# A change to a kernel

A Trainium2 kernel in raw Bass. Each change is traced through the code before it is run; then its result is given, and at the end why.

## The inputs

From the reference program:

~~~python
D_MODEL = 1024
BATCH = 1
SEQ = 512
DEPTH = 2
CHUNK = 64
Q_BLOCK = 128
HEAD_DIM = 64
ROPE_THETA = 10000.0
NORM_EPS = 1e-6
SB_HEADS = 8
SB_WIDTH = SB_HEADS * HEAD_DIM
SW_HEADS = 8
SW_KV_HEADS = 2
SW_WINDOW = 128
SW_WINDOW_CHUNKS = SW_WINDOW // CHUNK
SW_WIDTH = SW_HEADS * HEAD_DIM
SW_KV_WIDTH = SW_KV_HEADS * HEAD_DIM
DF_HEADS = 4
DF_WIDTH = DF_HEADS * 2 * HEAD_DIM
N_BRANCH = 3
IN_SPLIT_WIDTHS = (SB_WIDTH, SB_WIDTH, SB_WIDTH, SB_WIDTH,
                   SW_WIDTH, SW_KV_WIDTH, SW_KV_WIDTH, SW_WIDTH,
                   DF_WIDTH, DF_WIDTH, DF_WIDTH, DF_WIDTH,
                   N_BRANCH * D_MODEL)
IN_WIDTH = sum(IN_SPLIT_WIDTHS)
kernel_name = "hybrid_stickbreak_swa_sink_diffattn_adaln"
_drawn_inputs = setup_inputs
def setup_inputs(seed: int = 0) -> dict:
    key = jax.random.key(seed)
    ks = jax.random.split(key, 20)
    def nrm(k, shape, std):
        return jax.random.normal(k, shape, jnp.float32) * std
    return {
        "x": nrm(ks[0], (BATCH, SEQ, D_MODEL), 1.0),
        "c": nrm(ks[1], (BATCH, D_MODEL), 1.0),
        "norm_gain": 1.0 + nrm(ks[2], (DEPTH, D_MODEL), 0.01),
        "w_ada": nrm(ks[3], (DEPTH, D_MODEL, 3 * D_MODEL), 0.5 * D_MODEL ** -0.5),
        "b_ada": nrm(ks[4], (DEPTH, 3 * D_MODEL), 0.02),
        "w_in": nrm(ks[5], (DEPTH, D_MODEL, IN_WIDTH), D_MODEL ** -0.5),
        "sinks": nrm(ks[6], (DEPTH, SW_HEADS), 0.5),
        "lambda_q1": nrm(ks[7], (DEPTH, HEAD_DIM), 0.1),
        "lambda_k1": nrm(ks[8], (DEPTH, HEAD_DIM), 0.1),
        "lambda_q2": nrm(ks[9], (DEPTH, HEAD_DIM), 0.1),
        "lambda_k2": nrm(ks[10], (DEPTH, HEAD_DIM), 0.1),
        "df_subln_gain": 1.0 + nrm(ks[11], (DEPTH, 2 * HEAD_DIM), 0.01),
        "w_sb_out": nrm(ks[12], (DEPTH, SB_WIDTH, D_MODEL), SB_WIDTH ** -0.5),
        "w_sw_out": nrm(ks[13], (DEPTH, SW_WIDTH, D_MODEL), SW_WIDTH ** -0.5),
        "w_df_out": nrm(ks[14], (DEPTH, DF_WIDTH, D_MODEL), DF_WIDTH ** -0.5),
        "w_out": nrm(ks[15], (DEPTH, D_MODEL, D_MODEL), D_MODEL ** -0.5),
        "final_gain": 1.0 + nrm(ks[16], (D_MODEL,), 0.01),
    }
def setup_inputs(seed=0):
    import zlib
    import numpy as np
    out = dict(_drawn_inputs(seed))
    spreads = {}
    factors = {'norm_gain': 8.0,
     'b_ada': 3.63,
     'sinks': 8.0,
     'lambda_q1': 8.0,
     'lambda_k1': 8.0,
     'lambda_q2': 8.0,
     'lambda_k2': 8.0,
     'df_subln_gain': 8.0,
     'final_gain': 5.725}
    for name, (base, spread) in spreads.items():
        noise = np.random.default_rng([zlib.crc32(name.encode()), seed]).standard_normal(out[name].shape)
        drawn = base * np.exp(spread * noise) if base else spread * noise
        out[name] = __import__('jax').numpy.asarray(drawn.astype(out[name].dtype))
    for name, factor in factors.items():
        out[name] = (out[name] * factor).astype(out[name].dtype)
    return out
~~~

## The kernel

This version passes the check below. Parts that the changes do not touch are left out, as marked.

~~~python
import math
from contextlib import ExitStack
import numpy as np
import concourse.bass as bass
from concourse import mybir
F32 = mybir.dt.float32
F32R = mybir.dt.float32r
ALU = mybir.AluOpType
ACT = mybir.ActivationFunctionType
AX = mybir.AxisListType
P = 128
D = 1024
S = 512
DEPTH = 2
HD = 64
EPS = 1e-6
KT = D // P
QB = S // P
BW = 512
BKT = BW // P
CW = 256
SCALE = HD ** -0.5
CLIP = 30.0
# ... lines 24 to 28 left out
SB, DF, SW = 0, 1, 2
# ... lines 30 to 47 left out
    for br in range(3):
        columns(("z", br), Z_COL[br], 2)
        tiles[-4:] = [("z", 4 * br + i) + t[2:] for i, t in enumerate(tiles[-4:])]
        for half in range(2):
# ... lines 52 to 59 left out
CHUNKS, TILES = plan_chunks_and_tiles()
# ... lines 61 to 71 left out
BATCHES = ([(SB, j, i) for j in range(4) for i in range(QB)] + [(DF, j, i) for j in range(4) for i in range(QB)]
           + [(SW, g, i) for g in range(2) for i in range(QB)])
NB = len(BATCHES)
SCORE_SLOTS = (list(range(10, 26)) + list(range(26, 38)) + list(range(42, 46)) + [50, 51, 53, 54, 56, 57, 62, 64])
SCORES_AT = {s: b for b, s in enumerate(SCORE_SLOTS)}
MIX_AT = {s + 3: b for b, s in enumerate(SCORE_SLOTS)}
# ... lines 78 to 80 left out
FILLS_OF = {SB: 2, DF: 1, SW: 2}
# ... lines 82 to 104 left out
TURN, PIECE = plan_turns()
NTURN, NPIECE = len(TURN), len(PIECE)
TURNS_BEFORE = 2
ROPES = [t for t, x in enumerate(TILES) if x[0] in ("swq", "swk", "dfq", "dfk")]
COPIES = [t for t, x in enumerate(TILES) if x[0] in ("swq", "swk", "swv", "dfq", "dfk")]
SIGMOIDS = [t for t, x in enumerate(TILES) if x[0] in ("z", "g")]
TMP_USE = {t: u for u, t in enumerate(COPIES + SIGMOIDS)}
# ... lines 112 to 117 left out
SIG_NO = {t: n for n, t in enumerate(SIGMOIDS)}
def program(nc, x, c, norm_gain, w_ada, b_ada, w_in, sinks, lambda_q1, lambda_k1, lambda_q2, lambda_k2,
# ... lines 120 to 124 left out
    with ctx:
# ... lines 126 to 134 left out
        def sem(name):
            return ctx.enter_context(nc.semaphore(name))
# ... lines 137 to 141 left out
        xm = sb("xm", [P, KT, S])
        off_sbq = place[0]
        sbq = sb("sbq", [P, 4, S])
# ... lines 145 to 147 left out
        sbv = sb("sbv", [P, QB, BW])
        off_swq = place[0]
        swq = sb("swq", [P, 4, S])
        swk = sb("swk", [P, 2, S])
        swv = sb("swv", [P, QB, P])
        dfq = sb("dfq", [P, 4, S])
        dfk = sb("dfk", [P, 4, S])
        dfv = sb("dfv", [P, QB, BW])
        tmp = sb("tmp", [P, 2, S])
        off_swapped = place[0]
        swapped = sb("swapped", [P, 2, S])
# ... lines 159 to 164 left out
        rstd = sb("rstd", [P, S])
# ... lines 166 to 168 left out
        cols = sb("cols", [P, 88])
# ... lines 170 to 172 left out
        lam_in = sb("lam_in", [P, DEPTH, 4, HD], at=off_swapped)
        lam_w = sb("lam_w", [P, DEPTH, 2, HD])
        lam_s = sb("lam_s", [P, DEPTH, 2, 2])
# ... lines 176 to 187 left out
        out_rows = sb("out_rows", [P, QB, D], at=off_sbk)
# ... lines 189 to 194 left out
        c_row, ng_row, ba_row, sg_row, fg_row = 0, 8, 8 + 8 * DEPTH, 8 + 32 * DEPTH, 8 + 33 * DEPTH
        n_rows = fg_row + 8
        proj = [pb(f"proj{i}", [P, S]) for i in range(2)]
        score = [pb(f"score{i}", [P, 2, S]) for i in range(2)]
        turned = pb("turned", [P, S])
        mixed = pb("mixed", [P, S])
        raw_in = [sem(f"raw_in{i}") for i in range(2)]
        w_hi_done, w_lo_done = sem("w_hi_done"), sem("w_lo_done")
        table_in, x_in, rows_in, small_in = sem("table_in"), sem("x_in"), sem("rows_in"), sem("small_in")
        ones_set, x_turned = sem("ones_set"), sem("x_turned")
        c_exp, c_step, lam_step, lam_exp = sem("c_exp"), sem("c_step"), sem("lam_step"), sem("lam_exp")
# ... lines 206 to 210 left out
        mod_done, gate_done, gs_done, lc_done = sem("mod_done"), sem("gate_done"), sem("gs_done"), sem("lc_done")
        a_scaled, a_full, a_hi_done, a_lo_done = sem("a_scaled"), sem("a_full"), sem("a_hi_done"), sem("a_lo_done")
        m_hi_done, m_lo_done = sem("m_hi_done"), sem("m_lo_done")
        proj_done, tmp_in = sem("proj_done"), sem("tmp_in")
        swap_in = [sem(f"swap_in{i}") for i in range(2)]
        rope_cos, rope_sin, rope_done, k_twice = sem("rope_cos"), sem("rope_sin"), sem("rope_done"), sem("k_twice")
        sbq_done, sbk_done, v_done = sem("sbq_done"), sem("sbk_done"), sem("v_done")
        scores_done = sem("scores_done")
        sb_weights, df_weights, sw_weights = sem("sb_weights"), sem("df_weights"), sem("sw_weights")
        turn_done, turn_free, piece_used = sem("turn_done"), sem("turn_free"), sem("piece_used")
        mix_done, mix_kept = sem("mix_done"), sem("mix_kept")
        sb_clip, sb_exp, sb_log, sb_soft, sb_cut = (sem("sb_clip"), sem("sb_exp"), sem("sb_log"), sem("sb_soft"),
                                                    sem("sb_cut"))
        sb_scan, sb_arg, sb_cap = sem("sb_scan"), sem("sb_arg"), sem("sb_cap")
        df_mask, df_max, df_neg, df_exp = sem("df_mask"), sem("df_max"), sem("df_neg"), sem("df_exp")
        df_rec, df_lam, df_part = sem("df_rec"), sem("df_lam"), sem("df_part")
        sw_mask, sw_max, sw_neg, sw_gap = sem("sw_mask"), sem("sw_max"), sem("sw_neg"), sem("sw_gap")
# ... lines 228 to 241 stand in the diff
            kind, i, _, _ = TILES[t]
            return {
                "sbq": lambda: (sbq_done, L * 4 + i + 1),
                "sbk": lambda: (sbk_done, L * 4 + i + 1),
                "sbv": lambda: (v_done, L * 8 + i + 1),
                "dfv": lambda: (v_done, L * 8 + 4 + i + 1),
# ... lines 248 to 254 stand in the diff
            kind, i, _, _ = TILES[t]
            if kind == "swv":
                return turn_done, turn_no(L, "swv") + 1
            if kind == "z":
                return y_lo_done, L * 12 + i + 1
            if kind == "g":
                return g_done, L * 24 + i + 1
            return rope_done, L * len(ROPES) + ROPE_NO[t] + 1
        def scores_read(L, b):
            if BATCHES[b][0] == SB:
                return sb_arg, L * 16 + b + 1
            if BATCHES[b][0] == DF:
# ... lines 267 to 276 left out
        def _(sp):
# ... lines 278 to 286 left out
            def load_chunk(L, ch):
                what, at, width = CHUNKS[ch]
# ... lines 289 to 323 left out
            with sp.Fori(0, DEPTH) as L:
# ... lines 325 to 327 left out
                for n in range(KT):
                    sp.wait_ge(x_new, (L + 1) * KT)
                    sp.dma_start(x_kept[n], xm[:, n, :]).then_inc(x_out, 16)
                for ch in range(2, NC + 1):
                    if ch == NC - 2:
                        for n in range(KT):
                            sp.wait_ge(x_out, (L + 1) * 16 * KT)
                            sp.wait_ge(m_lo_done, L * KT + n + 1)
                            sp.dma_start(xm[:, n, :], x_kept[n]).then_inc(x_back[n], 16)
                    sp.wait_ge(w_lo_done, L * NC + ch - 1)
                    if ch < NC:
                        load_chunk(L, ch)
                    else:
                        load_chunk((L + 1) % DEPTH, 0)
                    for t in range(FIRST_TILE[ch - 2], LAST_TILE[ch - 2] + 1):
                        around_tile(L, t)
# ... lines 344 to 353 stand in the diff
                for i, v in enumerate((lambda_q1, lambda_k1, lambda_q2, lambda_k2)):
                    pool.dma_start(lam_in[:, l, i, :], v[l].partition_broadcast(P)).then_inc(small_in, 16)
                pool.dma_start(sink_in[:, l, :], sinks[l].partition_broadcast(P)).then_inc(small_in, 16)
                pool.dma_start(li_in[:, l, :], layer_table[l].partition_broadcast(P)).then_inc(small_in, 16)
            def add_squares(Lp):
                for n in range(1, KT - 1):
# ... lines 360 to 362 left out
                    nc.gpsimd.tensor_tensor(wts[:, 0, 1, :], wts[:, 0, 0, :] if n == 1 else wts[:, 0, 1, :],
                                            wts[:, n % 2, 0, :], ALU.add).then_inc(sq_sum, 1)
            def rope(L, t):
# ... lines 366 to 368 left out
                nc.gpsimd.tensor_tensor(tmp[:, s, :], tmp[:, s, :], cos, ALU.mult).then_inc(rope_cos, 1)
                nc.gpsimd.tensor_tensor(swapped[:, s, :], swapped[:, s, :], sin, ALU.mult).then_inc(rope_sin, 1)
# ... lines 371 to 380 left out
            def ada_piece(L, e):
# ... lines 382 to 387 left out
                nc.gpsimd.tensor_tensor(v[:, 0:4], v[:, 0:4], v[:, 4:8], ALU.add).then_inc(ada_part, 1)
                pool.wait_ge(ada_part, 2 * m - 1)
                nc.gpsimd.tensor_tensor(v[:, 0:2], v[:, 0:2], v[:, 2:4], ALU.add).then_inc(ada_part, 1)
# ... lines 391 to 393 left out
                nc.gpsimd.tensor_tensor(ada_acc[:], v[:, 0, :], v[:, 1, :], ALU.add).then_inc(ada_sum, 1)
            pool.wait_ge(c_step, 3)
            add_squares(0)
            with pool.Fori(0, DEPTH) as L:
                for k in range(KT):
                    pool.wait_ge(a_hi_done, L * KT + k + 1)
# ... lines 400 to 410 stand in the diff
                        nc.gpsimd.tensor_tensor(y_lo[:, z % 4, :], tmp[:, s, :], y_hi[:, z % 4, :].bitcast(F32),
                                                ALU.subtract).then_inc(y_lo_done, 1)
                    if t + 2 in ADA_AT:
# ... lines 414 to 416 left out
                    for n in M_SPLITS.get(t - 1, ()):
                        pool.wait_ge(m_hi_done, L * KT + n + 1)
                        nc.gpsimd.tensor_tensor(a_lo[:, n, :], xm[:, n, :], a_hi[:, n, :].bitcast(F32),
                                                ALU.subtract).then_inc(m_lo_done, 1)
                add_squares(L + 1)
        @block.tensor
        def _(pe):
            def sum_squares(Lp, first=False):
                pe.wait_ge(sq_sum, Lp * 6 + 6)
                if not first:
                    pe.wait_ge(mix_kept, Lp * NB)
# ... lines 428 to 437 left out
            for k in range(KT):
                if k >= 2:
                    pe.wait_ge(x_new, k - 1)
                for m in range(QB):
                    last = nc.tensor.transpose(proj[k % 2][:, m * P:(m + 1) * P], x_rows[:, m, k * P:(k + 1) * P],
# ... lines 443 to 445 left out
            for k in range(KT):
                pe.wait_ge(ada_first_in[k % 4], 16 * (k // 4 + 1))
                for n in range(4):
                    last = nc.tensor.matmul(score[n // 2][0:1, n % 2, :], ccol[:, 2, k:k + 1],
# ... lines 450 to 455 left out
            for n in range(16):
                if n % 8 == 0:
                    pe.wait_ge(ada_row_kept[n // 8], 1)
                last = nc.tensor.matmul(turned[:, n:n + 1], ada_row[0:1, n * P:(n + 1) * P], ones[0:1, 0:1],
                                        start=True, stop=True)
            last.then_inc(turn_done, 1)
            def first_tiles(L):
                pe.wait_ge(w_lo_done, L * NC + 1)
                pe.wait_ge(x_new, (L + 1) * KT)
                W = [w[:, 0].rearrange("p (k n) -> p k n", k=KT) for w in (w_hi, w_lo)]
                for k in range(KT):
                    pe.wait_ge(a_lo_done, L * KT + k + 1)
                    for t in range(2):
                        for term in range(3):
                            last = nc.tensor.matmul(proj[t][:], W[(0, 0, 1)[term]][:, k, t * P:(t + 1) * P],
# ... lines 471 to 474 left out
            def tile_quarter(L, t, quarter):
# ... lines 476 to 480 left out
                if kind in ("sbv", "dfv"):
                    W = [w[:, ch % 2].rearrange("p (k n) -> p k n", k=KT) for w in (w_hi, w_lo)]
                    for n in range(12 * quarter, 12 * quarter + 12):
# ... lines 484 to 486 left out
                        last = nc.tensor.matmul(bank[:, m * CW:(m + 1) * CW], act[:, k, tok:tok + P],
                                                W[(0, 1, 0)[term]][:, k, :], start=(n % 24 == 0), stop=(n % 24 == 23))
                else:
                    kts = BKT if kind == "o" else KT
                    width = CHUNKS[ch][2] if kind != "o" else 512
                    W = [w[:, ch % 2, 0:kts * width].rearrange("p (k n) -> p k n", k=kts) for w in (w_hi, w_lo)]
                    R = (y_hi, y_lo) if kind == "o" else (a_hi, a_lo)
                    per = 3 * kts // 4
                    for n in range(per * quarter, per * quarter + per):
# ... lines 496 to 500 left out
                        last = nc.tensor.matmul(bank[:], W[(0, 0, 1)[term]][:, k, part * P:(part + 1) * P],
# ... lines 502 to 505 left out
            def scores(L, b):
# ... lines 507 to 519 left out
                for half in range(2):
                    h = slice(HD * half, HD * half + HD)
                    if br == SW:
                        lo = P if i == 0 else HD
                        for pair in range(2):
                            last = nc.tensor.matmul(out_[:, half, 256 * pair + lo:256 * pair + 256],
                                                    swq[h, 2 * j + pair, q0:q0 + P],
                                                    swk[h, j, q0 - P + lo:q0 + P], start=True, stop=True)
                    else:
                        q, k = (sbq, sbk) if br == SB else (dfq, dfk)
                        last = nc.tensor.matmul(out_[:, half, 0:n], q[h, j, q0:q0 + P], k[h, j, 0:n],
                                                start=True, stop=True)
                last.then_inc(scores_done, 1)
            def turn_weights(L, b, f):
                br, j, i = BATCHES[b]
                W = wts[:, b % 2]
# ... lines 536 to 538 left out
                if br == SW:
                    blocks = [W[:, half, 256 * f + P * kk:256 * f + P * kk + P]
                              for half in range(2) for kk in range(2) if i or kk]
                else:
                    blocks = [W[:, f, P * m:P * m + P] for m in range(i + 1)]
                for n, blk in enumerate(blocks):
                    last = nc.tensor.transpose(turned[:, n * P:(n + 1) * P], blk, ident)
                last.then_inc(turn_done, 1)
            def mix(L, b, f):
                br, j, i = BATCHES[b]
# ... lines 549 to 557 stand in the diff
                        pe.wait_ge(v_done, L * 8 + 4 + 2 * (j // 2) + 2)
                if br == SW:
                    kks = (0, 1) if i else (1,)
# ... lines 561 to 576 stand in the diff
                first_tiles(L)
                for t in range(2, NT):
                    b = MIX_AT.get(t)
                    fills = FILLS_OF[BATCHES[b][0]] if b is not None else 0
# ... lines 581 to 593 left out
                    if t == SWV_AT:
# ... lines 595 to 597 left out
                        for m in range(QB):
                            last = nc.tensor.transpose(turned[:, m * P:(m + 1) * P],
# ... lines 600 to 615 left out
            for n in range(KT):
# ... lines 617 to 619 left out
                for m in range(QB):
                    last = nc.tensor.transpose(proj[n % 2][:, m * P:(m + 1) * P], tmp[:, n % 2, m * P:(m + 1) * P],
                                               ident)
                last.then_inc(f_turned, 1)
        @block.scalar
        def _(act):
            def square(Lp, n):
                act.wait_ge(x_new, Lp * KT + n + 1)
                if n >= 2:
                    act.wait_ge(sq_sum, Lp * 6 + max(n - 2, 1))
                nc.scalar.activation(wts[:, n % 2, 0, :], xm[:, n, :], ACT.Square).then_inc(sq_done, 1)
            def rms(Lp):
                act.wait_ge(sq_total, Lp + 1)
                nc.scalar.activation(rstd[:], mixed[:], ACT.Ln, bias=eps, scale=1.0 / D).then_inc(ms_log, 1)
                act.wait_ge(ms_log, Lp + 1)
                nc.scalar.activation(rstd[:], rstd[:], ACT.Exp, scale=-0.5).then_inc(rstd_done, 1)
            eps = EPS
# ... lines 637 to 646 stand in the diff
                if ch >= 2:
                    act.wait_ge(proj_done, L * NT + LAST_TILE[ch - 2] + 1)
                w = KT * P if ch % NC >= NC - 2 else KT * CW
                nc.scalar.copy(w_hi[:, ch % 2, 0:w], w_raw[:, ch % 2, 0:w]).then_inc(w_hi_done, 1)
            act.wait_ge(raw_in[0], 16)
            nc.scalar.copy(w_hi[:, 0], w_raw[:, 0]).then_inc(w_hi_done, 1)
            act.wait_ge(ada_used, KT)
            nc.scalar.copy(ada_row[0:1, 0:D].rearrange("p (a n) -> p a n", a=2), score[0][0:1]
                           ).then_inc(ada_row_kept[0], 1)
            def weights_out(L, b):
                n, W = (BATCHES[b][2] + 1) * P, wts[:, b % 2]
                act.wait_ge(sb_cap, L * 16 + b + 1)
                nc.scalar.activation(W[:, :, 0:n], W[:, :, 0:n], ACT.Exp).then_inc(sb_weights, 1)
            def sigmoid(L, t):
# ... lines 661 to 675 stand in the diff
                if br == SB:
                    act.wait_ge(sb_clip, L * 16 + b + 1)
                    nc.scalar.activation(wk1[:, :, 0:n], wk1[:, :, 0:n], ACT.Exp).then_inc(sb_exp, 1)
                else:
                    act.wait_ge(df_neg, L * 16 + b - 16 + 1)
                    act.wait_ge(*weights_ready(L, b - 1))
                    for half in range(2):
                        last = nc.scalar.activation(wk1[:, half, 0:n], score[b % 2][:, half, 0:n], ACT.Exp,
                                                    bias=stat[:, b % 2, 1, half:half + 1],
                                                    accum_out=stat[:, b % 2, 2, half:half + 1])
                        last.then_inc(df_exp, 1)
# ... lines 687 to 690 left out
            def sw_exponentials(L, b):
                br, j, q = BATCHES[b]
                e, W, lo = b - 32, wts[:, b % 2], HD if q else P
                act.wait_ge(sw_neg, L * 8 + e + 1)
                act.wait_ge(turn_done, turn_no(L, ("mix", b - 2, FILLS_OF[BATCHES[b - 2][0]] - 1)) + 1)
                for hh in range(4):
                    half, pair = hh % 2, hh // 2
                    last = nc.scalar.activation(W[:, half, 256 * pair + lo:256 * pair + 256],
                                                score[b % 2][:, half, 256 * pair + lo:256 * pair + 256],
                                                ACT.Exp, bias=stat[:, b % 2, 1, hh:hh + 1],
                                                accum_out=stat[:, b % 2, 2, hh:hh + 1])
                    last.then_inc(sw_exp, 1)
                act.wait_ge(sw_gap, L * 8 + e + 1)
                nc.scalar.activation(stat[:, b % 2, 4, :], stat[:, b % 2, 3, :], ACT.Exp).then_inc(sw_sink, 1)
            def piece(L, b, f):
                br, j, q = BATCHES[b]
                g = PIECE[(b, f)]
                n = (4 if q else 2) * P if br == SW else (q + 1) * P
                if g >= 2:
                    act.wait_ge(piece_used, L * NPIECE + g - 1)
                act.wait_ge(turn_done, turn_no(L, ("mix", b, f)) + 1)
                nc.scalar.copy(wT[:, g % 2, 0:n], turned[:, 0:n]).then_inc(turn_free, 1)
            with act.Fori(0, DEPTH) as L:
                for k in range(KT):
                    act.wait_ge(a_full, L * KT + k + 1)
                    nc.scalar.copy(a_hi[:, k, :], wts[:, k % 2, 1, :]).then_inc(a_hi_done, 1)
                for t, (kind, i, ch, part) in enumerate(TILES):
                    b, mb = SCORES_AT.get(t - 1), MIX_AT.get(t)
                    br = BATCHES[b][0] if b is not None else None
                    fills = FILLS_OF[BATCHES[mb][0]] if mb is not None else 0
                    if t - 2 in SCORES_AT and BATCHES[SCORES_AT[t - 2]][0] == SB:
                        weights_out(L, SCORES_AT[t - 2])
                    if br in (SB, DF):
                        exponentials(L, b)
                    if fills:
                        piece(L, mb, 0)
                    if t - 1 in SIG_NO:
                        sigmoid(L, t - 1)
                    if br == SB:
                        logarithms(L, b)
                    if fills == 2:
                        piece(L, mb, 1)
                    if br == SW:
# ... lines 734 to 736 left out
                    if t + 1 in NORM_AT:
                        j = NORM_AT[t + 1]
                        act.wait_ge(mix_kept, L * NB + 32)
# ... lines 740 to 757 left out
                    if t in COPY_NO:
# ... lines 759 to 762 left out
                        nc.scalar.mul(tmp[:, u % 2, :], bank[:], SCALE if kind in ("swq", "dfq") else 1.0
                                      ).then_inc(tmp_in, 1)
                    elif kind == "sbq":
                        act.wait_ge(proj_done, L * NT + t + 1)
                        nc.scalar.mul(sbq[:, i, :], bank[:], SCALE).then_inc(sbq_done, 1)
                    elif kind == "w" and i:
                        square(L + 1, i - 1)
                    for n in M_SPLITS.get(t, ()):
                        act.wait_ge(proj_done, L * NT + slot_of("g", 23) + 1)
                        act.wait_ge(merged, L * 16 + 8 + n + 1)
# ... lines 773 to 788 stand in the diff
            nc.vector.reciprocal(ccol[:, 0, :], ccol[:, 1, :]).then_inc(c_step, 1)
            dve.wait_ge(c_step, 2)
# ... lines 791 to 796 stand in the diff
            dve.wait_ge(lam_step, 3)
            nc.vector.tensor_tensor(layer_cols[:, :, 0:1], lam_s[:, :, 0, 0:1], li_in[:, :, 0:1], ALU.subtract
                                    ).then_inc(lam_step, 1)
# ... lines 800 to 809 stand in the diff
            dve.wait_ge(ada_used, KT)
            nc.vector.tensor_copy(ada_row[0:1, D:2 * D].rearrange("p (a n) -> p a n", a=2), score[1][0:1]
                                  ).then_inc(ada_row_kept[1], 1)
            dve.wait_ge(turn_done, 2)
            nc.vector.tensor_copy(mod_next[:, 0:16], turned[:, 0:16]).then_inc(turn_free, 1)
            def split_lo(L, ch):
                dve.wait_ge(w_hi_done, L * NC + ch + 1)
                w = KT * P if ch % NC >= NC - 2 else KT * CW
                nc.vector.tensor_tensor(w_lo[:, ch % 2, 0:w], w_raw[:, ch % 2, 0:w], w_hi[:, ch % 2, 0:w].bitcast(F32),
                                        ALU.subtract).then_inc(w_lo_done, 1)
            def soften(L, b):
                br, j, q = BATCHES[b]
# ... lines 822 to 862 left out
            def softmax_with_sink(L, b):
# ... lines 864 to 869 left out
                nc.vector.tensor_tensor(st[:, 5, :], st[:, 2, :], st[:, 4, :], ALU.add).then_inc(sw_sum, 1)
# ... lines 871 to 873 left out
                nc.vector.tensor_tensor(four(W, lo), four(W, lo),
                                        by_head(st[:, 0, :]).unsqueeze(3).broadcast_to([P, 2, 2, 256 - lo]), ALU.mult
                                        ).then_inc(sw_weights, 1)
            def clip(L, t):
# ... lines 878 to 888 stand in the diff
                e = tmp[:, s, :]
                dve.wait_ge(z_sig, m)
                nc.vector.tensor_tensor(e, proj[t % 2][:], e, ALU.mult).then_inc(z_silu, 1)
                dve.wait_ge(z_silu, m)
                dve.wait_ge(mix_kept, L * NB + (16, 32, NB)[br])
                if br == DF:
                    dve.wait_ge(norm_rstd, L * 4 + j + 1)
                    nc.vector.tensor_tensor(e, e, wk2[:, j % 2, :], ALU.mult).then_inc(norm_used, 1)
                    dve.wait_ge(norm_used, L * 4 + j + 1)
                    nc.vector.scalar_tensor_tensor(out=e, in0=dfq[:, j, :], scalar=df_gain, in1=e, op0=ALU.mult,
                                                   op1=ALU.mult).then_inc(z_full, 1)
                else:
                    nc.vector.tensor_tensor(e, e, (sbq if br == SB else swq)[:, j, :], ALU.mult).then_inc(z_full, 1)
# ... lines 902 to 913 left out
            with dve.Fori(0, DEPTH) as L:
# ... lines 915 to 934 left out
                for t, (kind, i, ch, part) in enumerate(TILES):
                    b = SCORES_AT.get(t - 1)
                    if b is not None:
# ... lines 938 to 951 left out
                        else:
# ... lines 953 to 955 left out
                            nc.vector.memset(v[0:HD, :, :, 192:256], NEG).then_inc(sw_mask, 1)
                            dve.wait_ge(turn_done, turn_no(L, ("mix", b - 2, FILLS_OF[BATCHES[b - 2][0]] - 1)) + 1)
                            if q:
                                nc.vector.memset(v[HD:P, :, :, 64:128], NEG)
                            nc.vector.memset(wts[:, b % 2].rearrange("p a (b n) -> p a b n", b=2)[:, :, :, 0:HD], 0.0
                                             ).then_inc(sw_mask, 1)
                            dve.wait_ge(sw_mask, 2 * m)
                            nc.vector.tensor_reduce(by_head(st[:, 0, :]), four(sc[:], lo), AX.X, ALU.max
                                                    ).then_inc(sw_max, 1)
                            dve.wait_ge(sw_max, m)
                            nc.vector.scalar_tensor_tensor(out=st[:, 1, :], in0=st[:, 0, :], scalar=-1.0,
                                                           in1=neg_sink[:, 4 * j:4 * j + 4], op0=ALU.mult,
                                                           op1=ALU.min).then_inc(sw_neg, 1)
# ... lines 969 to 976 stand in the diff
                        gate_branch(L, t - 1)
                    if b is not None:
                        if br == SB:
                            soften(L, b)
                        elif br == DF:
                            softmax_difference(L, b)
                        else:
                            softmax_with_sink(L, b)
# ... lines 985 to 997 stand in the diff
                        nc.vector.tensor_copy(swv[:], turned[:].rearrange("p (m n) -> p m n", m=QB)
                                              ).then_inc(turn_free, 1)
                    if t in ADA_AT:
                        e = ADA_AT[t]
# ... lines 1002 to 1004 left out
                    if t == GATE_AT:
                        dve.wait_ge(turn_free, turn_no(L, ("ada", 7)) + 1)
                        nc.vector.tensor_tensor(mod[:, 16:24], mod_next[:, 16:24],
                                                cols[:, bass.ds(ba_row + 24 * L + 16, 8)], ALU.add
                                                ).then_inc(gate_done, 1)
                    bank = proj[t % 2]
                    if kind in ("sbk", "sbv", "dfv"):
# ... lines 1012 to 1014 left out
                        else:
                            v, cc = (sbv if kind == "sbv" else dfv), i // 2 * CW
                            nc.vector.tensor_copy(v[:, 2 * part:2 * part + 2, cc:cc + CW],
# ... lines 1018 to 1022 left out
                    elif kind == "w":
                        dve.wait_ge(gate_done, L + 1)
                        dve.wait_ge(x_back[i], (L + 1) * 16)
                        dve.wait_ge(proj_done, L * NT + t + 1)
# ... lines 1027 to 1045 stand in the diff
    inv = np.float32(1.0) / (np.float32(10000.0) ** (np.arange(0, HD, 2, dtype=np.float32) / np.float32(HD)))
    ang = inv[:, None] * np.arange(S, dtype=np.float32)[None, :]
    cos, sin = np.cos(ang), np.sin(ang)
    tables = np.concatenate([np.eye(P), below, np.where(below, 0.0, NEG), np.tile(cos, (4, 1)),
                             np.concatenate([-sin, sin, -sin, sin])], axis=1).astype(np.float32)
    first = [0.8 - 0.6 * math.exp(-0.3 * i) for i in range(DEPTH)]
# ... lines 1052 to 1068 left out
~~~

## The check

Each version is built for the chip and then run in the instruction-level simulator with its race detector on. The run must end, and the outputs must be finite and agree with the reference within bounds. A version can fail by a data race, a semaphore race, a deadlock, NaN or inf, wrong values, a read of memory that it has not written, or a refusal by the build. The simulator fills memory that was never written with NaN and refuses most reads of bytes that still belong to an earlier tile.

## Change 1, to the kernel above

~~~diff
--- before.py
+++ after.py
@@ -228,14 +228,12 @@
         sw_exp, sw_sink, sw_sum, sw_rec = sem("sw_exp"), sem("sw_sink"), sem("sw_sum"), sem("sw_rec")
         norm_sq, norm_rstd, norm_used = sem("norm_sq"), sem("norm_rstd"), sem("norm_used")
         z_silu, z_full = sem("z_silu"), sem("z_full")
-        u_in, u_exp, u_log, zu_arg, gu_arg, z_sig = (sem("u_in"), sem("u_exp"), sem("u_log"), sem("zu_arg"),
-                                                     sem("gu_arg"), sem("z_sig"))
+        u_in, u_exp, u_log, u_arg, z_sig = sem("u_in"), sem("u_exp"), sem("u_log"), sem("u_arg"), sem("z_sig")
         y_hi_done, y_lo_done = sem("y_hi_done"), sem("y_lo_done")
         g_done, o_mul, merged = sem("g_done"), sem("o_mul"), sem("merged")
         x_back = [sem(f"x_back{i}") for i in range(KT)]
         x_new, x_out = sem("x_new"), sem("x_out")
-        f_scaled, f_full, f_turned, f_kept, out_done = (sem("f_scaled"), sem("f_full"), sem("f_turned"),
-                                                        sem("f_kept"), sem("out_done"))
+        f_full, f_turned, f_kept, out_done = sem("f_full"), sem("f_turned"), sem("f_kept"), sem("out_done")
         def turn_no(L, key):
             return TURNS_BEFORE + L * NTURN + TURN[key]
         def tile_read(L, t):
@@ -248,7 +246,7 @@
                 "z": lambda: (z_silu, L * 12 + i + 1),
                 "o": lambda: (o_mul, L * 24 + i + 1),
                 "w": lambda: (x_new, (L + 1) * KT + i + 1),
-                "g": lambda: (u_in, L * 36 + SIG_NO[t] + 1),
+                "g": lambda: (u_arg, L * 36 + SIG_NO[t] + 1),
             }.get(kind, lambda: (tmp_in, L * len(COPIES) + COPY_NO[t] + 1))()
         def tmp_used(L, u):
             t = next(t for t in TMP_USE if TMP_USE[t] == u)
@@ -344,10 +342,12 @@
                     for t in range(FIRST_TILE[ch], LAST_TILE[ch] + 1) if ch < NC else ():
                         if t in ADA_AT and ADA_AT[t]:
                             load_ada(L, ADA_AT[t])
-            for m in range(QB):
-                sp.wait_ge(f_kept, KT)
-                sp.dma_start(out[0, m * P:(m + 1) * P, :], out_rows[:, m, :]).then_inc(out_done, 16)
-            sp.wait_ge(out_done, 16 * QB)
+            for half in range(2):
+                cc = slice(half * BW, (half + 1) * BW)
+                sp.wait_ge(f_kept, 4 * half + 4)
+                sp.dma_start(out[0].rearrange("(m p) d -> p m d", p=P)[:, :, cc], out_rows[:, :, cc]
+                             ).then_inc(out_done, 16)
+            sp.wait_ge(out_done, 32)
         @block.gpsimd
         def _(pool):
             for l in range(DEPTH):
@@ -400,11 +400,6 @@
                     nc.gpsimd.tensor_tensor(a_lo[:, k, :], wts[:, k % 2, 1, :], a_hi[:, k, :].bitcast(F32),
                                             ALU.subtract).then_inc(a_lo_done, 1)
                 for t, (kind, i, ch, part) in enumerate(TILES):
-                    if t - 1 in SIG_NO and TILES[t - 1][0] == "g":
-                        s, g = TMP_USE[t - 1] % 2, TILES[t - 1][1]
-                        pool.wait_ge(u_log, L * 36 + SIG_NO[t - 1] + 1)
-                        nc.gpsimd.tensor_tensor(tmp[:, s, :], tmp[:, s, :], swapped[:, s, :], ALU.subtract
-                                                ).then_inc(gu_arg, 1)
                     if t - 1 in SIG_NO and TILES[t - 1][0] == "z":
                         s, z = TMP_USE[t - 1] % 2, TILES[t - 1][1]
                         pool.wait_ge(y_hi_done, L * 12 + z + 1)
@@ -549,9 +544,10 @@
                 g = PIECE[(b, f)]
                 W = wT[:, g % 2]
                 pe.wait_ge(turn_free, turn_no(L, ("mix", b, f)) + 1)
+                half_bank = mixed[:, 256 * (b % 2):256 * (b % 2) + 256]
                 if f == 0:
-                    if b:
-                        pe.wait_ge(mix_kept, L * NB + b)
+                    if b >= 2:
+                        pe.wait_ge(mix_kept, L * NB + b - 1)
                     if br == SB and j == 0 and i == 0:
                         pe.wait_ge(v_done, L * 8 + 4)
                     if br == DF and i == 0:
@@ -561,16 +557,16 @@
                     for half in range(2):
                         for x_, kk in enumerate(kks):
                             blk = half * len(kks) + x_
-                            last = nc.tensor.matmul(mixed[HD * half:HD * half + HD, f * P:(f + 1) * P],
+                            last = nc.tensor.matmul(half_bank[HD * half:HD * half + HD, f * P:(f + 1) * P],
                                                     swv[:, i - 1 + kk, HD * j:HD * j + HD],
                                                     W[:, blk * P:(blk + 1) * P],
                                                     start=(x_ == 0), stop=(x_ == len(kks) - 1))
                 else:
                     for m in range(i + 1):
                         if br == SB:
-                            o_, v = mixed[HD * f:HD * f + HD, 0:P], sbv[:, m, P * j + HD * f:P * j + HD * f + HD]
+                            o_, v = half_bank[HD * f:HD * f + HD, 0:P], sbv[:, m, P * j + HD * f:P * j + HD * f + HD]
                         else:
-                            o_, v = mixed[:, 0:P], dfv[:, m, P * j:P * j + P]
+                            o_, v = half_bank[:, 0:P], dfv[:, m, P * j:P * j + P]
                         last = nc.tensor.matmul(o_, v, W[:, m * P:(m + 1) * P], start=(m == 0), stop=(m == i))
                 last.then_inc(piece_used, 1)
             with pe.Fori(0, DEPTH) as L:
@@ -637,10 +633,10 @@
             nc.scalar.preload_act_table_set("natural_log_exp_and_others")
             act.wait_ge(turn_free, 1)
             nc.scalar.activation(ccol[:, 0, :], cols[:, c_row:c_row + 8], ACT.Exp, scale=-1.0).then_inc(c_exp, 1)
+            for n in range(KT):
+                square(0, n)
             act.wait_ge(lam_step, 2)
             nc.scalar.activation(lam_s[:, :, 1, :], lam_s[:, :, 0, :], ACT.Exp).then_inc(lam_exp, 1)
-            for n in range(KT):
-                square(0, n)
             rms(0)
             def split_hi(L, ch):
                 act.wait_ge(raw_in[ch % 2], (L * NRAW + (ch + 1) // 2 + (1 - ch % 2)) * 16)
@@ -661,15 +657,14 @@
                 kind, i, _, _ = TILES[t]
                 s, m = TMP_USE[t] % 2, L * 36 + SIG_NO[t] + 1
                 act.wait_ge(u_in, m)
-                nc.scalar.activation(swapped[:, s, :], tmp[:, s, :], ACT.Exp).then_inc(u_exp, 1)
+                nc.scalar.activation(swapped[:, s, :], tmp[:, s, :], ACT.Exp, scale=-1.0).then_inc(u_exp, 1)
                 act.wait_ge(u_exp, m)
                 nc.scalar.activation(swapped[:, s, :], swapped[:, s, :], ACT.Ln, bias=1.0).then_inc(u_log, 1)
+                act.wait_ge(u_arg, m)
                 if kind == "z":
-                    act.wait_ge(zu_arg, L * 12 + i + 1)
-                    nc.scalar.activation(tmp[:, s, :], tmp[:, s, :], ACT.Exp).then_inc(z_sig, 1)
+                    nc.scalar.activation(tmp[:, s, :], tmp[:, s, :], ACT.Exp, scale=-1.0).then_inc(z_sig, 1)
                 else:
-                    act.wait_ge(gu_arg, L * 24 + i + 1)
-                    nc.scalar.activation(sbq[:, i % 4, :], tmp[:, s, :], ACT.Exp).then_inc(g_done, 1)
+                    nc.scalar.activation(sbq[:, i % 4, :], tmp[:, s, :], ACT.Exp, scale=-1.0).then_inc(g_done, 1)
             def exponentials(L, b):
                 br, j, q = BATCHES[b]
                 n = (q + 1) * P
@@ -773,16 +768,15 @@
                         nc.scalar.copy(a_hi[:, n, :], xm[:, n, :]).then_inc(m_hi_done, 1)
                 square(L + 1, KT - 1)
                 rms(L + 1)
+            for n in range(KT):
+                act.wait_ge(f_turned, n + 1)
+                nc.scalar.copy(out_rows[:, :, n * P:(n + 1) * P],
+                               proj[n % 2][:].rearrange("p (m n) -> p m n", m=QB)).then_inc(f_kept, 1)
         @block.vector
         def _(dve):
             nc.vector.memset(ones[:], 1.0).then_inc(ones_set, 1)
             dve.wait_ge(turn_done, 1)
             nc.vector.tensor_copy(cols[:, 0:n_rows], turned[:, 0:n_rows]).then_inc(turn_free, 1)
-            dve.wait_ge(small_in, DEPTH * 6 * 16)
-            nc.vector.tensor_tensor(lam_w[:], lam_in[:, :, 0::2, :], lam_in[:, :, 1::2, :], ALU.mult
-                                    ).then_inc(lam_step, 1)
-            dve.wait_ge(lam_step, 1)
-            nc.vector.tensor_reduce(lam_s[:, :, 0, :], lam_w[:], AX.X, ALU.add).then_inc(lam_step, 1)
             dve.wait_ge(c_exp, 1)
             nc.vector.tensor_scalar(ccol[:, 1, :], ccol[:, 0, :], 1.0, None, ALU.add).then_inc(c_step, 1)
             dve.wait_ge(c_step, 1)
@@ -791,6 +785,14 @@
             dve.wait_ge(turn_free, 1)
             nc.vector.tensor_tensor(ccol[:, 2, :], ccol[:, 0, :], cols[:, c_row:c_row + 8], ALU.mult
                                     ).then_inc(c_step, 1)
+            for k in range(KT):
+                dve.wait_ge(x_turned, k + 1)
+                nc.vector.tensor_copy(xm[:, k, :], proj[k % 2][:]).then_inc(x_new, 1)
+            dve.wait_ge(small_in, DEPTH * 6 * 16)
+            nc.vector.tensor_tensor(lam_w[:], lam_in[:, :, 0::2, :], lam_in[:, :, 1::2, :], ALU.mult
+                                    ).then_inc(lam_step, 1)
+            dve.wait_ge(lam_step, 1)
+            nc.vector.tensor_reduce(lam_s[:, :, 0, :], lam_w[:], AX.X, ALU.add).then_inc(lam_step, 1)
             dve.wait_ge(lam_exp, 1)
             nc.vector.tensor_tensor(lam_s[:, :, 0, 0:1], lam_s[:, :, 1, 1:2], lam_s[:, :, 1, 0:1], ALU.subtract
                                     ).then_inc(lam_step, 1)
@@ -800,10 +802,6 @@
             nc.vector.tensor_tensor(layer_cols[:, :, 1:2], cols[:, sg_row:fg_row].unsqueeze(2), li_in[:, :, 1:2],
                                     ALU.mult).then_inc(lam_step, 1)
             nc.vector.tensor_scalar(layer_cols[:, :, 2:10], sink_in[:], -1.0, None, ALU.mult).then_inc(lam_step, 1)
-            dve.wait_ge(c_step, 3)
-            for k in range(KT):
-                dve.wait_ge(x_turned, k + 1)
-                nc.vector.tensor_copy(xm[:, k, :], proj[k % 2][:]).then_inc(x_new, 1)
             dve.wait_ge(w_hi_done, 1)
             nc.vector.tensor_tensor(w_lo[:, 0], w_raw[:, 0], w_hi[:, 0].bitcast(F32), ALU.subtract
                                     ).then_inc(w_lo_done, 1)
@@ -878,11 +876,12 @@
                 s, u = TMP_USE[t] % 2, TMP_USE[t]
                 dve.wait_ge(*tmp_used(L, u - 2))
                 dve.wait_ge(proj_done, L * NT + t + 1)
-                nc.vector.tensor_scalar(tmp[:, s, :], proj[t % 2][:], CLIP, None, ALU.min).then_inc(u_in, 1)
-            def gate_argument(L, t):
-                s, i = TMP_USE[t] % 2, TILES[t][1]
-                dve.wait_ge(u_log, L * 36 + SIG_NO[t] + 1)
-                nc.vector.tensor_tensor(tmp[:, s, :], tmp[:, s, :], swapped[:, s, :], ALU.subtract).then_inc(zu_arg, 1)
+                nc.vector.tensor_scalar(tmp[:, s, :], proj[t % 2][:], -CLIP, None, ALU.max).then_inc(u_in, 1)
+            def softplus(L, t):
+                s, m = TMP_USE[t] % 2, L * 36 + SIG_NO[t] + 1
+                dve.wait_ge(u_log, m)
+                nc.vector.scalar_tensor_tensor(out=tmp[:, s, :], in0=proj[t % 2][:], scalar=-1.0,
+                                               in1=swapped[:, s, :], op0=ALU.mult, op1=ALU.max).then_inc(u_arg, 1)
             def gate_branch(L, t):
                 _, i, _, _ = TILES[t]
                 s, br, j, m = TMP_USE[t] % 2, i // 4, i % 4, L * 12 + i + 1
@@ -969,8 +968,8 @@
                             dve.wait_ge(sw_neg, m)
                             nc.vector.tensor_tensor(st[:, 3, :], st[:, 1, :], neg_sink[:, 4 * j:4 * j + 4],
                                                     ALU.subtract).then_inc(sw_gap, 1)
-                    if t - 1 in SIG_NO and TILES[t - 1][0] == "z":
-                        gate_argument(L, t - 1)
+                    if t - 1 in SIG_NO:
+                        softplus(L, t - 1)
                     if t in SPLIT_LO_AT:
                         split_lo(L, SPLIT_LO_AT[t])
                     if t - 1 in SIG_NO and TILES[t - 1][0] == "z":
@@ -985,13 +984,14 @@
                     if t in MIX_AT:
                         mb = MIX_AT[t]
                         br, j, q = BATCHES[mb]
+                        at = 256 * (mb % 2)
                         dve.wait_ge(piece_used, L * NPIECE + PIECE[(mb, FILLS_OF[br] - 1)] + 1)
                         if br == SW:
                             nc.vector.tensor_copy(swq[:, 2 * j:2 * j + 2, q * P:(q + 1) * P],
-                                                  mixed[:, 0:2 * P].rearrange("p (a n) -> p a n", a=2)
+                                                  mixed[:, at:at + 2 * P].rearrange("p (a n) -> p a n", a=2)
                                                   ).then_inc(mix_kept, 1)
                         else:
-                            nc.vector.tensor_copy((sbq if br == SB else dfq)[:, j, q * P:(q + 1) * P], mixed[:, 0:P]
+                            nc.vector.tensor_copy((sbq if br == SB else dfq)[:, j, q * P:(q + 1) * P], mixed[:, at:at + P]
                                                   ).then_inc(mix_kept, 1)
                     if t == SWV_AT:
                         dve.wait_ge(turn_done, turn_no(L, "swv") + 1)
@@ -1027,19 +1027,12 @@
                         nc.vector.scalar_tensor_tensor(out=xm[:, i, :], in0=bank[:], scalar=mod[:, 16 + i:17 + i],
                                                        in1=xm[:, i, :], op0=ALU.mult, op1=ALU.add).then_inc(x_new, 1)
             dve.wait_ge(rstd_done, DEPTH + 1)
-            for n in range(KT + 1):
-                if n < KT:
-                    if n >= 2:
-                        dve.wait_ge(f_turned, n - 1)
-                    nc.vector.tensor_tensor(swapped[:, n % 2, :], xm[:, n, :], rstd[:], ALU.mult).then_inc(f_scaled, 1)
-                    dve.wait_ge(f_scaled, n + 1)
-                    nc.vector.tensor_scalar(tmp[:, n % 2, :], swapped[:, n % 2, :],
-                                            cols[:, fg_row + n:fg_row + n + 1], None, ALU.mult).then_inc(f_full, 1)
-                if n >= 1:
-                    k = n - 1
-                    dve.wait_ge(f_turned, k + 1)
-                    nc.vector.tensor_copy(out_rows[:, :, k * P:(k + 1) * P],
-                                          proj[k % 2][:].rearrange("p (m n) -> p m n", m=QB)).then_inc(f_kept, 1)
+            for n in range(KT):
+                if n >= 2:
+                    dve.wait_ge(f_turned, n - 1)
+                nc.vector.scalar_tensor_tensor(out=tmp[:, n % 2, :], in0=xm[:, n, :],
+                                               scalar=cols[:, fg_row + n:fg_row + n + 1], in1=rstd[:],
+                                               op0=ALU.mult, op1=ALU.mult).then_inc(f_full, 1)
 def shape_tables():
     q, k = np.arange(P)[:, None], np.arange(P)[None, :]
     below = (k < q)
~~~

### Trace

1. The hunks, in order.
- Semaphores: `zu_arg` and `gu_arg` merge into `u_arg`; `f_scaled` is removed.
- `tile_read` for "g": `u_arg` replaces `u_in`.
- SP output: two column-half DMAs waiting on `f_kept` 4 and 8; `out_done` 32.
- GpSimd: the "g" subtract and its `u_log` wait are removed.
- PE `mix`: `half_bank` of PSUM `mixed`; the `mix_kept` wait drops from `b` to `b - 1`; the matmul outputs move to `half_bank`.
- ACT prologue: `square(0, n)` moves ahead of the `lam_step` wait.
- ACT `sigmoid`: `scale=-1.0`, wait on `u_arg`.
- ACT tail: the copy from `proj` to `out_rows`, incrementing `f_kept`.
- DVE prologue: the `xm` copies move ahead of the `lam_w` block; `wait_ge(c_step, 3)` is removed.
- DVE `clip` becomes max with `-CLIP`; `softplus` replaces `gate_argument` and reads `proj`, for "z" and "g".
- DVE copy out of `mixed` at offset `at`.
- DVE tail: one `scalar_tensor_tensor` into `tmp`.

2. The bank. `mixed = pb("mixed", [P, S])` holds 512 fp32 per partition, 2 KiB. The six PSUM tensors take 1+1+2+2+1+1 = 8 banks, all there are, so `mixed` is one bank. Even batches use columns 0:256 and odd batches 256:512. Both halves lie in that bank.

3. The waits around `mixed`. DVE copies batch `mb` after `dve.wait_ge(piece_used, ...)` and increments `mix_kept`, so `mix_kept` reaches `L*NB + b + 1` when the copy of batch b completes. The old PE wait, `L * NB + b`, meant that copy b-1 was done. The new one is `pe.wait_ge(mix_kept, L * NB + b - 1)` for `b >= 2`, which means only copy b-2.
- L=0, b=0 (slot 13): no wait; PE writes `mixed[0:64, 0:128]`, then `mixed[64:128, 0:128]`; DVE reads `mixed[:, 0:128]`, `mix_kept` becomes 1.
- b=1 (slot 14): no `mix_kept` wait; PE writes `mixed[0:64, 256:384]`.
- b=2: waits for 1, writes columns 0:128; copy 0 is done, copy 1 (columns 256:384) may be running.
- b=17 (DF): waits for 16, writes `mixed[:, 256:384]`; copy 16 may be running.
- b=39 (SW): waits for 38, writes columns 256:512.
Byte reuse is closed: each half is rewritten only after its own copy. Bank sharing is open: DVE's read of batch b-1 covers all 128 partitions, so every quadrant that PE writes for batch b.

4. Does another wait order copy b-1 before `mix(L, b, 0)`? Take b=1.
- `pe.wait_ge(turn_free, turn_no(L, ("mix", b, f)) + 1)` is met by ACT's `piece` copy. `piece` waits on `piece_used` and `turn_done`, both from PE.
- `turn_weights(L, 1, 0)` needs the weights of batch 1, scored at slot 11. DVE's `soften` for it sits at t=12, and `weights_out` on ACT at t=13, both before or independent of DVE's copy of batch 0 at t=13.
- On ACT at t=14, ahead of `piece(L, 1, 0)`: `weights_out(L, 2)` waits on `sb_cap` from `soften` at DVE t=13, which is issued before the `MIX_AT` copy in that slot. That gives no order.
- Next is `exponentials(L, 3)`, since `SCORES_AT.get(13)` is 3. It waits `act.wait_ge(sb_clip, L * 16 + b + 1)`. With the same `b = SCORES_AT.get(t - 1)`, DVE handles batch 3 at t=14, after copy 0 in its queue.
The increment of `sb_clip` is in lines left out. If it sits at the head of DVE's t=14, a chain exists from an instruction issued after copy 0 to `mix(L, 1, 0)`. That chain is issue order on DVE, not the copy's own semaphore. If the `sb_clip` increment is on a DVE compute instruction, the chain closes b=1: a wait met by it also covers the copy issued before it on DVE.

5. Slots where that chain is absent. `SCORE_SLOTS` gives b=0..27 at slots 10..37, b=28..31 at 42..45, b=32..39 at 50, 51, 53, 54, 56, 57, 62, 64.
- b=27 mixes at t=40, copy 26 is at t=39. On ACT at t=40, `SCORES_AT.get(39)` is None and slot 38 is no score slot, so `piece(L, 27, 0)` comes first in the slot. The weights of batch 27 come from `softmax_difference` at DVE t=38, before copy 26.
- Likewise b=26 at t=39 against copy 25 at t=38: `softmax_difference(L, 27)` precedes that copy, and `SCORES_AT.get(38)` is None.
- b=31 at t=48 against copy 30 at t=47 has the same shape.
PE's waits at lines 581 to 593 and in `tile_quarter` are left out. The printed `tile_read(L, t-2)` values refer to slots two back, and nothing printed makes PE wait for DVE work issued after copy 26. So PE may write `mixed[:, 256:...]` while DVE reads `mixed[:, 0:128]`. The Trainium skill, "PSUM — Partial Sum Buffer", states that two engines on one bank and quadrant collide even at disjoint columns, with wrong reads. This is an unordered PSUM bank conflict.

6. Written-bits. `start=(m == 0)` clears bits over the whole bank, not data. Matmuls run in program order, batch b-1's groups end before batch b's begin, and each group opens with `start`. Sums are intact. `sum_squares` still waits `mix_kept` at `Lp * NB`, all 40 copies.

7. Sigmoid values. With u = max(p, -30), `swapped` = ln(1 + e^(-u)); `softplus` writes max(-p, swapped); the last Exp gives e^(-tmp). For p = 0: e^(-0.693) = 0.5. For p = -50: max(50, 30) = 50, e^(-50). For p = 100: ln(1) = 0, result 1. Values are finite and equal the sigmoid.

8. Sigmoid order. `u_arg` now counts every sigmoid tile in order, 36 a layer, matching `L * 36 + SIG_NO[t] + 1`. `softplus` overwrites `tmp` after `u_log`, which follows ACT's read of it. It has one PSUM input, on DVE, which is legal. For "g", `tile_read` holds PE off `proj[t % 2]` until `u_arg`; for "z", `z_silu` follows `z_sig`, which follows `u_arg`. DVE's `softplus` at slot t+1 needs ACT's `sigmoid` at t+1, whose earlier waits are met at the head of that DVE slot, as the old `gate_argument` position required. No cycle appears in printed lines.

9. Prologue. `square(0, n)` needs `x_new` and `sq_sum`; GpSimd needs `c_step` 3, which DVE issues before the copies. DVE's `lam_exp` wait comes after all eight copies and `lam_step` 2. The dropped `c_step` wait guarded no buffer that the `xm` copies touch. This closes.

10. Tail. ACT reads `proj[n % 2]` after `f_turned` n+1; `f_kept` counts 1..8 on one engine. Half 0, columns 0:512, needs n=0..3, so 4; half 1 needs 8. Two DMAs give 32. DVE rewrites `tmp[:, n % 2]` after `f_turned` n-1. PE's waits at lines 617 to 619 are left out; both `f_full` and `f_kept` keep their counts.

11. Weighing. Values, counts and operands check out. The one fault found is the relaxed `mix_kept` wait on a single bank: it is likely covered in the early batches and uncovered in printed lines at b=26, 27 and 31 of layer 0, among others. The run is expected to stop there, or as early as b=1, on a PSUM bank conflict between PE's write and DVE's read of `mixed`.

Verdict before the run: it fails with a data race (chance of passing: 14 in 100).

### Result

The version failed with a data race.

~~~text
PsumBankConflict: PSUM bank conflict (core 0): PE WRITE(mixed) and the earlier DVE READ(mixed) both use PSUM bank 7, partitions 0-31, and nothing orders them: the earlier instruction is DVE instruction #333 and engine PE is only synchronized with DVE instructions through #331.
Prior Instruction I-13655 : DVE TensorCopy wait:S[piece_used]>=R[DVE_tmp_13652] out=[dt.float32@dfq_61_set+1280:[[2048, 128], [1, 128]]] in=[dt.float32@mixed_set:[[512, 128], [1, 128]]]  update:S[mix_kept]++1
Current Instruction I-5731 :  PE Matmult wait:S[mix_kept]>=R[PE_tmp_5728] out=[dt.float32@mixed_set+256:[[512, 128], [1, 128]]] in=[dt.float32@wT_69_set+512:[[1024, 128], [1, 128]], dt.float32@dfv_63_set+256:[[2048, 128], [1, 128]]] start_tensor_calc=True stop_tensor_calc=False tile_size=(128, 128) tile_position=(0, 0) 
~~~

## Trying a fix

Step 5 found this: DVE #333 copies batch 26 from `mixed` into `dfq+1280`, while PE's batch 27 writes `mixed+256`, also bank 7; PE knows DVE only through #331. PE must wait for batch b-1's own copy, since all eight banks are taken.

~~~diff
--- before.py
+++ after.py
@@ -547,6 +547,6 @@
                 half_bank = mixed[:, 256 * (b % 2):256 * (b % 2) + 256]
                 if f == 0:
-                    if b >= 2:
-                        pe.wait_ge(mix_kept, L * NB + b - 1)
+                    if b:
+                        pe.wait_ge(mix_kept, L * NB + b)
                     if br == SB and j == 0 and i == 0:
                         pe.wait_ge(v_done, L * 8 + 4)
~~~

For b = 27 the wait becomes `L * NB + 27`, reached only when DVE's copy of batch 26 completes, so the bank has one user at a time. The alternating halves stay. The same wait did not deadlock in the version before the change, and no count changes. The remaining risk is a fault in the new `softplus`, prologue or tail that the early stop hid; the printed waits show none. Chance of passing: 88 in 100.

The patched version passed the check.

The pass confirms that the restored wait cures the fault and, with the retained hunks, meets the check; no hunk was tested alone, and the patched version was not run on a chip. The wait adds no more order than one shared bank needs. It gives up the overlap of one batch's matmuls with the previous batch's copy, so the column halves remain but no longer serve it. No printed line shows another place to mend.

## Why change 1 failed

The rule comes from the Trainium skill, "PSUM — Partial Sum Buffer": two engines must be kept apart per bank and quadrant, even at disjoint columns. Before the change, `pe.wait_ge(mix_kept, L * NB + b)` made PE wait for the copy of the previous batch. On a chip an overlap of the two can raise `PSUM_COLLISION` and give the reader wrong data (not run).

The trace in hindsight. Steps 2 and 3 hold and decide the case; step 5 named the reported pair.

Step 4's chain through `sb_clip` rested on left-out lines. The result settles that the checker did not stop "as early as b=1", as step 11 allowed. Step 5's b=26 against copy 25 was not reported; left-out lines likely order it. Its b=31 case was likely not reached. Steps 8 and 10 rested partly on left-out waits; the patched version keeps those changes and passes, and no second fault was named.

To carry over. When a change double-buffers a PSUM tensor by columns and loosens the wait to match, work out whether both halves lie in one 2 KiB bank on the same quadrants. If they do, the writer must still be ordered after the previous reader, by its own wait or by another chain of waits, in every slot of the schedule, gaps included.
